# A change to a kernel

A Trainium2 kernel in Tile. Each change is traced through the code before it is run; then its result is given, and at the end why.

## The inputs

From the reference program:

~~~python
D_MODEL = 1024
BATCH = 1
SEQ = 512
DEPTH = 1
D_FF = 2816
A_WIDTH = 512
A_GROUPS = 8
A_GROUP_DIM = A_WIDTH // A_GROUPS
CHUNK = 128
B_HEADS = 8
B_QK_DIM = 64
B_V_DIM = 2 * B_QK_DIM
B_WIDTH = B_HEADS * B_V_DIM
ROPE_THETA = 500000.0
ROT_DIM = B_QK_DIM // 4
Q_BLOCK = 128
NORM_EPS = 1e-6
LN_EPS = 1e-5
COL_SIZES = (D_MODEL, D_MODEL, 2 * A_WIDTH,
             B_HEADS * 2 * B_QK_DIM, B_HEADS * 2 * B_QK_DIM, B_WIDTH)
IN_COLS = sum(COL_SIZES)
COL_SPLITS = tuple(int(c) for c in np.cumsum(COL_SIZES)[:-1])
_first_inputs = first_inputs
_narrow_inputs = first_inputs
D_SSM = 512
SSM_GROUP = 16
N_SSM_GROUPS = D_SSM // SSM_GROUP
SSM_STATE = 64
D_ATTN = D_MODEL - D_SSM
HEAD_DIM = 64
N_Q_HEADS = D_ATTN // HEAD_DIM
N_KV_HEADS = 2
Q_PER_KV = N_Q_HEADS // N_KV_HEADS
KV_DIM = N_KV_HEADS * HEAD_DIM
D_IN = D_SSM + D_ATTN + 2 * KV_DIM
WINDOW = 128
BLOCK = 128
N_BUCKETS = 32
MAX_DISTANCE = 128
CONV_WIDTH = 3
N_MOD = 6
EPS = 1e-6
NEG_INF = -1e30
def setup_inputs(seed=0):
    out = dict(first_inputs(seed))
    for name, value in second_inputs(seed + 1).items():
        if name != "x":
            out[name + "_2"] = value
    return out
def setup_inputs(seed=0):
    import zlib
    import numpy as np
    out = dict(_drawn_inputs(seed))
    spreads = {}
    factors = {'a_ln_gain': 4.415,
     'a_ln_bias': 4.485,
     'b_lambda_q1': 53.12,
     'norm1_w_2': 4.799,
     'lam_re_2': 64.0,
     'lam_im_2': 38.496,
     'log_dt_2': 45.56,
     'ssm_b_re_2': 48.976,
     'ssm_b_im_2': 52.64,
     'ssm_c_re_2': 53.52,
     'ssm_c_im_2': 51.296,
     'b_glu_2': 8.0,
     'q_norm_w_2': 8.0,
     'k_norm_w_2': 8.0,
     'sinks_2': 189.535,
     'out_norm_ssm_2': 6.604,
     'out_norm_attn_2': 6.439,
     'norm2_w_2': 4.353,
     'conv_b_2': 8.0}
    for name, (base, spread) in spreads.items():
        noise = np.random.default_rng([zlib.crc32(name.encode()), seed]).standard_normal(out[name].shape)
        drawn = base * np.exp(spread * noise) if base else spread * noise
        out[name] = jnp.asarray(drawn.astype(out[name].dtype))
    for name, factor in factors.items():
        out[name] = (out[name] * factor).astype(out[name].dtype)
    return out
~~~

## The kernel

This version passes the check below. Parts that the changes do not touch are left out, as marked.

~~~python
import math
from collections import deque
from contextlib import ExitStack
import numpy as np
import concourse.bass as bass
import concourse.tile as tile
from concourse import mybir
from concourse._compat import with_exitstack
from concourse.masks import make_identity
F32 = mybir.dt.float32
F32R = mybir.dt.float32r
I32 = mybir.dt.int32
# ... lines 13 to 17 left out
P = 128
S = 512
D = 1024
DFF = 2816
NFF = DFF // P
# ... lines 23 to 43 left out
def hybrid_blocks_kernel(ctx: ExitStack, tc: tile.TileContext, A: dict, out: bass.AP):
    nc = tc.nc
    A = {k: (v[0] if v.shape[0] == 1 and len(v.shape) > 1 else v) for k, v in A.items()}
# ... lines 47 to 50 left out
    rp = ctx.enter_context(tc.tile_pool(name="raw", bufs=3))
    wp = ctx.enter_context(tc.tile_pool(name="split", bufs=3))
# ... lines 53 to 55 left out
    V, SC, G, T = nc.vector, nc.scalar, nc.gpsimd, nc.tensor
    count = [0]
    def nm(s):
        count[0] += 1
        return f"{s}_{count[0]}"
    def slot(d=F32):
        n = nm("a")
        return apool.tile([P, 512], d, tag="a", name=n)
# ... lines 64 to 69 left out
    def const(shape, name, d=F32):
        return cp.tile(shape, d, tag=name, name=name)
    def dram(shape, name):
# ... lines 73 to 78 stand in the diff
            s.left, s.tiles = [], {}
# ... lines 80 to 92 stand in the diff
        def pump(s, most=3):
            while s.nraw < len(s.raws):
                src, (a, b), own = s.raws[s.nraw]
                if own is not None:
                    if s.first[s.nraw] > s.nsplit + own:
# ... lines 98 to 100 left out
                    s.tiles[s.nraw] = t
# ... lines 102 to 105 left out
                n = nm("raw")
                t = rp.tile([P, 2048], F32, tag="raw", name=n)
                v = t[:, : a * b].rearrange("p (a b) -> p a b", b=b)
                if isinstance(src, list):
                    n = a // len(src)
                    for i, part in enumerate(src):
                        nc.sync.dma_start(v[:, i] if n == 1 else v[:, n * i : n * i + n], part)
                else:
                    nc.sync.dma_start(v, src)
# ... lines 115 to 121 stand in the diff
            if any(r not in s.tiles for r in rids):
                s.finish()
            assert all(r in s.tiles for r in rids), (rid, s.nraw, s.live)
            raw = tuple(s.tiles[r] for r in rids) if several else s.tiles[rid]
            if fn is not None:
                fn(raw)
                s.ready[s.nsplit] = None
            else:
                v = view(raw)
                a, b = (4, 256) if isinstance(v, list) else (len(v), 512) if several else v.shape[1:]
                n = nm("w")
                hi = wp.tile([P, 1024], F32R, tag="hi", name=n + "h")
                lo = wp.tile([P, 1024], F32R, tag="lo", name=n + "l")
                hi = hi[:, : a * b].rearrange("p (a b) -> p a b", b=b)
                lo = lo[:, : a * b].rearrange("p (a b) -> p a b", b=b)
                if isinstance(v, list):
                    parts = [(q, *(t[:, :, P * g : P * g + P].rearrange("p k (j h) -> p k j h", j=8) for t in (hi, lo)))
                             for g, q in enumerate(v)]
                elif several:
                    parts = [(q, hi[:, i], lo[:, i]) for i, q in enumerate(v)]
# ... lines 142 to 146 left out
                def rest():
# ... lines 148 to 157 left out
        def used(s, rid):
            for r in rid if isinstance(rid, tuple) else (rid,):
                s.left[r] -= 1
                if s.left[r] == 0:
                    s.live -= s.raws[r][2] is None
                    del s.tiles[r]
            s.pump()
        def finish(s):
            while s.rest:
                s.rest.popleft()()
        def ahead(s, n=2):
            s.finish()
            while s.nsplit < len(s.units):
                have = sum(1 for i in range(s.ntaken, s.nsplit) if s.units[i][2] is None)
                if have >= n:
                    break
                s.split()
        def take(s, keep=2):
            while s.units[s.ntaken][2] is not None:
                if s.ntaken >= s.nsplit:
                    s.split()
                s.ntaken += 1
            if s.ntaken >= s.nsplit:
                s.split()
            s.finish()
# ... lines 183 to 190 stand in the diff
        return w[r0 : r0 + nk * P, c0 : c0 + nc_].rearrange("(k p) c -> p k c", p=P)
    def add_cols(w, c0, ncols, also=None, fillers=None):
        for c in range(c0, c0 + ncols, 256):
            r = ws.raw(kview(w, 0, 8, c, 256), (8, 256))
            for j in range(2):
                ws.unit(r, lambda t, j=j: t[:, :, j * P : (j + 1) * P],
                        also=also and not j and (lambda t, i=(c - c0) // 256: also(t, i)))
            if fillers:
                add_mod(fillers.popleft())
    def add_slab(w, c0, ncols=512, r0=0, nk=8, kpu=2, also=None):
        kpr = 2048 // ncols
        for k in range(0, nk, kpr):
            n = min(kpr, nk - k)
            r = ws.raw(kview(w, r0 + k * P, n, c0, ncols), (n, ncols))
            for j in range(0, n, kpu):
                ws.unit(r, lambda t, j=j: t[:, j : j + kpu, :], also=also and (lambda t, k=k, j=j: also(t[:, j : j + kpu], k + j)))
# ... lines 207 to 221 left out
    def add_pairs(wa, a0, wb, b0, fillers=(), start=False, also=None):
        fillers = deque(fillers)
        for p in range(NFF // 2):
            if start and p == 0:
                for j in range(2):
                    for w, c in ((wa, a0), (wb, b0)):
                        ws.unit(ws.raw(kview(w, 0, 8, c + j * P, P), (8, P)), lambda t: t)
                continue
            ra = ws.raw(kview(wa, 0, 8, a0 + p * 256, 256), (8, 256))
            rb = ws.raw(kview(wb, 0, 8, b0 + p * 256, 256), (8, 256))
            for j in range(2):
                for i, r in enumerate((ra, rb)):
                    ws.unit(r, lambda t, j=j: t[:, :, j * P : (j + 1) * P],
                            also=(lambda t, i=i: also(t, i)) if also and p == 0 and j == 1 else None)
            for _ in range(2):
                if fillers:
                    add_mod(fillers.popleft())
        return fillers
    def add_mod(it):
        cg, k = it
        r = ws.raw(A["w_mod_2"][k * P : (k + 1) * P, cg * 2048 : (cg + 1) * 2048].rearrange("p (a b) -> p a b", b=512), (4, 512))
        ws.unit(r, fn=lambda t, cg=cg, k=k: mod_step(t, cg, k))
    def add_down(w, fillers=()):
        fillers = deque(fillers)
        for r_ in range(2):
            for k in range(0, NFF, 4):
                n = min(4, NFF - k)
                r = ws.raw(kview(w, k * P, n, r_ * 512, 512), (n, 512))
                for j in range(0, n, 2):
                    ws.unit(r, lambda t, j=j: t[:, j : j + 2, :])
                if fillers:
# ... lines 253 to 258 stand in the diff
        def blk(r, c, j0, n):
            return v[r][:, j0 : j0 + n, c * 512 : c * 512 + 512]
        chunks = [(0, 4), (4, 4), (8, 3)]
        units = [(0, j, min(2, JP - j)) for j in range(0, JP, 2)]
        main = []
        for q in ORDER:
            add = {"q1": (0, 1), "q5": (1, 1), "q6": (1, 0)}.get(q)
# ... lines 266 to 281 stand in the diff
                        side_ids[j] = ids
                also = None
                if q == "q3":
                    also = lambda ts, js=js: [nc.gpsimd.dma_start(t, blk(0, 1, i, 1)[:, 0], accum_op=ALU.add) for t, i in zip(ts, js)]
                ws.unit(side_ids[j] if q == "q7" else ids, lambda ts: ts, also=also)
    side_ids = {}
    def pair_order(i):
        return ("q1", "q5", "q6", "q3", "q7", "q2", "q4") if i else ("q1", "q2", "q5", "q6", "q7", "q3", "q4")
    HALF = (NFF - 2) // 2
    GROUPS = HALF // 2
    class Sums:
        def __init__(s, name, w, c0):
            n = HALF * P
            s.blk = {(r, c): w[512 * r : 512 * r + 512, c0 + 2 * P + c * n : c0 + 2 * P + c * n + n] for r in range(2) for c in range(2)}
            s.t = {k: dram([512, n], f"{name}_t{k}") for k in range(1, 5)}
        def of(s, q):
            return {"q1": s.blk[0, 0], "q2": s.blk[1, 0], "q3": s.blk[1, 1], "q4": s.t[4], "q5": s.t[1], "q6": s.t[2], "q7": s.t[3]}[q]
        def phases(s):
            b, t = s.blk, s.t
            for adds, pairs in ((False, ((1, b[0, 0]), (3, b[1, 1]))), (True, ((1, b[0, 1]), (3, b[0, 1]))), (False, ((2, t[1]),)),
                                (True, ((2, b[1, 1]),)), (False, ((4, t[2]),)), (True, ((4, b[1, 0]),))):
                ops = []
                for to, src in pairs:
                    for r in range(0, 512, P):
                        if adds:
                            ops.append(lambda o=t[to][r : r + P], i=src[r : r + P]: nc.gpsimd.dma_start(o, i, accum_op=ALU.add))
                        else:
                            ops.append(lambda o=t[to][r : r + P], i=src[r : r + P]: nc.sync.dma_start(o, i))
                yield ops
    def sums_beside(*sums):
# ... lines 312 to 330 stand in the diff
    w_in = A["w_in"]
    add_cols(w_in, 2048, 512)
    for c0 in (2560, 3072, 3584, 4096, 4608, 5120, 5632):
        add_slab(w_in, c0)
        add_mod(mods.popleft())
    add_mod(mods.popleft())
# ... lines 337 to 339 left out
    add_cols(A["b_w_proj"], 0, 1024, fillers=mods)
    add_cols(A["w_out"], 0, 1024, fillers=mods)
    add_fast_pairs(gate2, A["ffn2_w_gate"], 0, up2, A["ffn2_w_up"], 0, mods)
    assert not mods
    add_down(A["ffn2_w_down"])
    add_slab(A["w_in_2"], 1024, 256, kpu=4, also=lambda v, k: shift_rows("kv", v, k, 0))
    for i in range(2):
        add_slab(A["w_in_2"], 512 + 256 * i, 256, kpu=4, also=lambda v, k, i=i: shift_rows(("q", i), v, k, 0))
    add_cols(A["w_in_2"], 0, 512, also=lambda v, i: shift_rows(("u", i), v, 0, 0))
    last = add_half(A["w_out_2"], 512, most=3)
# ... lines 350 to 356 stand in the diff
        ws.finish()
        for _ in range(n):
            while sides:
# ... lines 360 to 362 left out
                except StopIteration:
                    sides.popleft()
    def drain():
        while sides:
            tick()
# ... lines 368 to 384 left out
    def load_cols(specs, name, eng=nc.gpsimd):
        rows = slot()
        at, n = {}, 0
        for key, src, r, halves in specs:
# ... lines 389 to 417 left out
    first = load_cols([("ffn1_norm", rows_of("ffn1_norm"), 8, False)], "colsN", nc.sync)
# ... lines 419 to 426 left out
        for _ in range(n):
# ... lines 428 to 433 left out
    st = {}
    def mm(p, a, b, first, last):
        T.matmul(p, a, b, start=first, stop=last)
# ... lines 437 to 444 left out
    waiting = deque()
    def later(fn):
        waiting.append(fn)
        while len(waiting) > 1:
            waiting.popleft()()
    def flush():
        while waiting:
            waiting.popleft()()
    def sumsq(m, src, scale=1.0, before=None, eng=None):
# ... lines 454 to 457 left out
        SC.activation(q, src, AF.Square, scale=scale)
        def rest():
# ... lines 460 to 464 left out
    def new_x(m, gain, src, to, scale=1.0, eng=None):
        h, l = slot(F32R), slot(F32R)
        SC.activation(h, src, AF.Copy, scale=gain)
        to[0][m], to[1][m] = h, l
# ... lines 469 to 476 left out
        SC.activation(h, src, AF.Copy, scale=scale)
        V.scalar_tensor_tensor(l, src, scale, f32(h), ALU.mult, ALU.subtract)
        return h, l
    def steps(*fns):
        def gen():
            for f in fns:
                f()
                yield
        sides.append(gen())
    def nop():
# ... lines 487 to 510 left out
    def rsqrt_small(dst, src, scale, which=0):
        SC.activation(dst, src, AF.Sqrt, bias=eps_t[:, which : which + 1], scale=scale)
        V.reciprocal(dst, dst)
    def interleaved(pa, pb, wa, wb, hook, after=False):
# ... lines 515 to 526 left out
    def woven_pair(hook):
        wa, wb = ws.take(1), ws.take(1)
# ... lines 529 to 531 left out
    def pair_layer(n, done, ticks, last, begin=0, mid=None):
        for i in range(begin, n):
            if i == n - 1:
                last()
            if i == 0:
                wa = ws.take(0 if mid else 1)
                wb = ws.take(0 if mid else 1)
                pa, pb = ps(), ps()
                interleaved(pa, pb, wa, wb, mid)
                ws.ahead(2)
                tick(ticks)
            else:
                prs = []
                for _ in range(2):
                    w = ws.take()
                    p = ps()
                    for k in range(8):
                        mmw(p, w[0][:, k], w[1][:, k], xh[k], xl[k], k == 0, k == 7)
                        if k == 3:
                            ws.finish()
                            if ticks > 1:
                                tick()
                    prs.append(p)
                    tick(max(1, ticks - 1))
                pa, pb = prs
            done(i, pa, pb)
    def cols_layer(n, done, src_h, src_l, ticks=1, mid=None):
        for i in range(0, n, 2):
            pair = []
            if i == 0:
                wa = ws.take(1)
                wb = ws.take(1)
# ... lines 564 to 585 left out
    def slab_layer(done, ticks=1):
# ... lines 587 to 601 left out
    def half_layer(n, src_h, src_l, done, ticks=1, mid=None):
# ... lines 603 to 619 left out
    class Down:
        def __init__(s, hid):
            s.hid, s.parts = hid, {}
        def start(s):
            s.ahead(0, 0, 2)
        def ahead(s, rnd, k, n):
            for _ in range(n):
                if k >= NFF:
                    rnd, k = rnd + 1, 0
                if rnd < 2 and (rnd, k) not in s.parts:
                    s.parts[rnd, k] = split_act(s.hid[k])
                k += 1
    def down_layer(down, token_major, done, ticks=1):
        parts = down.parts
        for rnd in range(2):
            pt = [ps() for _ in range(4)]
            for u in range(NFF // 2):
                w = ws.take()
                down.ahead(rnd, 2 * u + 2, 4 if u == NFF // 2 - 1 else 2)
                order = [(kk, t) for kk in range(2) for t in range(4)]
                if u == NFF // 2 - 1:
                    order = [(kk, t) for t in range(4) for kk in range(2)]
                for kk, t in order:
                    k = 2 * u + kk
                    h, l = parts[rnd, k]
                    if token_major:
                        mmx(pt[t], h[:, t * P : (t + 1) * P], l[:, t * P : (t + 1) * P], w[0][:, kk], w[1][:, kk],
                            k == 0, k == NFF - 1)
                    else:
                        mmw(pt[t], w[0][:, kk, t * P : (t + 1) * P], w[1][:, kk, t * P : (t + 1) * P], h, l,
                            k == 0, k == NFF - 1)
                    if u == NFF // 2 - 1 and kk == 1:
                        done(rnd, t, pt[t])
                    if (kk, t) == order[3]:
                        ws.finish()
                del parts[rnd, 2 * u], parts[rnd, 2 * u + 1]
                tick(ticks)
    class FastPairs:
# ... lines 658 to 664 stand in the diff
                        10: [lambda: s.cut("q4")]}
        def source(s, q, k):
            t, at = {"q1": (s.x[k], 0), "q2": (s.x[k + 4], 0), "q4": (s.x[k + 4], 1), "q6": (s.x[k], 0), "q7": (s.x[k], 1),
                     "q5": (s.g[k], 1), "q3": (s.g[k], 0)}[q]
            return t[:, 256 * at : 256 * at + 256]
        def cut(s, q):
            for k in range(4):
                src = s.source(q, k)
                p = s.parts[q, k] = slot(F32R)
                SC.activation(p[:, :256], src, AF.Copy)
                s.half.append((p, src))
        def cut_rest(s):
            while s.half:
                p, src = s.half.popleft()
                V.tensor_tensor(p[:, 256:], src, f32(p[:, :256]), ALU.subtract)
# ... lines 680 to 685 left out
        def s2(s, k):
            e = s.x[k][:, :256]
            V.tensor_tensor(e, s.g[k][:, 256:], e, ALU.subtract)
# ... lines 689 to 691 left out
        def run(s, ticks, last):
            at = 0
            for i in range(GROUPS):
                bank, kept = {}, {}
                for q in pair_order(i):
                    for j in range(2):
# ... lines 698 to 700 left out
                        while s.late and s.late[0][0] <= at:
                            s.late.popleft()[1]()
                        small_work = s.beside.pop(at, [])
                        if q == "q2":
                            b = bank["x", j] = ps()
                        elif q in ("q1", "q5"):
                            b = bank["y" if q == "q1" else "z", j] = ps()
                        else:
                            b = bank["z" if q == "q3" else "y", j]
                        fresh = q in ("q1", "q2", "q5")
                        for f in small_work:
                            f()
                        for k in range(4):
                            for a in range(2):
                                p = s.parts[q, k]
                                h, l = p[:, :256], p[:, 256:]
                                wh, wl = w[0][:, 4 * a + k], w[1][:, 4 * a + k]
                                for n, (v, u) in enumerate(((wh, h), (wh, l), (wl, h))):
                                    T.matmul(b[:, 256 * a : 256 * a + 256], v, u, start=fresh and k == 0 and a == 0 and n == 0,
                                             stop=k == 3 and n == 2, skip_group_check=True)
                            if k == 1:
# ... lines 722 to 727 stand in the diff
            while s.late:
                s.late.popleft()[1]()
        def evict(s, at, i, q, j, b, kept):
            m = 2 + 2 * i + j
            def keep(key):
                def f():
                    o = kept[key, j] = slot()
                    SC.copy(o, b)
# ... lines 736 to 748 stand in the diff
                "q7": [out("q5", m + HALF, 1, ALU.subtract, True)], "q4": [last]}[q])
    def ffn(next_gain, ticks, mid=None, fast=None):
        hid = [None] * NFF if fast else []
# ... lines 752 to 757 left out
        def gate_up(i, pg, pu):
# ... lines 759 to 765 left out
            while held:
                gate_up_1(*held.pop(0))
        def gate_up_1(pg, pu):
# ... lines 769 to 771 left out
            SC.activation(g, g, AF.Silu)
            V.tensor_tensor(u, pu, r, ALU.mult)
            V.tensor_tensor(u, u, g, ALU.mult)
            hid.append(u)
        def first(k):
# ... lines 777 to 782 left out
        def normed(k):
            xn[k] = slot()
            V.scalar_tensor_tensor(xn[k], x[k], C[fast][:, k : k + 1], st["r"], ALU.mult, ALU.mult)
            if k == 3:
                layer.cut("q1")
            if k == 1:
# ... lines 789 to 795 stand in the diff
            SC.activation(o, t[:, :256], AF.Silu)
            def rest():
                V.tensor_tensor(o, t[:, 256:], o, ALU.mult)
            return rest
        down = Down(hid)
        if fast:
            xn = [None] * 8
            layer = FastPairs(xn, halves)
            pairs = [woven_pair(first), woven_pair(normed)]
            tick()
            def scaled(t):
                V.tensor_tensor(t[0], t[0], r, ALU.mult)
                SC.activation(t[0], t[0], AF.Silu)
                V.tensor_tensor(t[1], t[1], r, ALU.mult)
            r = st["r"]
            steps(*[nop] * 16)
            for i in range(2):
                t = [slot(), slot()]
                for o, p in zip(t, pairs[i]):
# ... lines 815 to 825 stand in the diff
        def done(rnd, t, p):
            m = 4 * rnd + t
            if m == 4:
                warm_sqrt()
            n = slot()
            V.scalar_tensor_tensor(n, p, 0.5, x[m], ALU.mult, ALU.add)
            x[m] = n
            new_x(m, C[next_gain][:, m : m + 1], n, (xh, xl))
            if m == 7:
                flush()
        down_layer(down, False, done)
# ... lines 837 to 842 left out
    def sin_cos(sin, cos, a):
        SC.activation(sin, a, AF.Sin)
        SC.activation(cos, a, AF.Abs)
        SC.activation(cos, cos, AF.Sin, scale=-1.0, bias=halfpi)
    E = {}
# ... lines 848 to 871 left out
        for key, g in (("q", gq), ("k", gk)):
# ... lines 873 to 918 left out
        for half in range(2):
# ... lines 920 to 922 left out
        for half in range(2):
# ... lines 924 to 943 left out
    def prep_cols():
# ... lines 945 to 955 left out
        cb = A["conv_b_2"].rearrange("(k p) -> k p", p=P)
# ... lines 957 to 960 left out
        for _ in range(16):
# ... lines 962 to 973 left out
    def prep_bias():
        rb = slot()
# ... lines 976 to 984 left out
        for b, lo, hi in t5_runs():
# ... lines 986 to 1078 left out
        for half in range(2):
# ... lines 1080 to 1187 left out
    modT = const([P, 48], "modT")
# ... lines 1189 to 1238 left out
    def shift_rows(key, v, k0, c, pool=True):
        if not pool:
            a = part[key] = slot()
            for k in range(8):
                if k:
                    V.scalar_tensor_tensor(a[:, 0:256], v[:, k], modT[:, c + k : c + k + 1], a[:, 0:256], ALU.mult, ALU.add)
                else:
                    V.tensor_scalar(a[:, 0:256], v[:, k], modT[:, c : c + 1], None, ALU.mult)
            return
        for k in range(k0, k0 + v.shape[1], 2):
            b = slot()
            G.tensor_tensor(b.rearrange("p (k c) -> p k c", c=256), v[:, k - k0 : k - k0 + 2],
                            modT[:, c + k : c + k + 2].unsqueeze(2).broadcast_to([P, 2, 256]), ALU.mult)
            if k == 0:
                part[key] = b
            else:
                G.tensor_tensor(part[key], part[key], b, ALU.add)
        if k == 6:
            G.tensor_tensor(part[key][:, 0:256], part[key][:, 0:256], part[key][:, 256:512], ALU.add)
# ... lines 1258 to 1269 left out
        SC.activation(xh[m], p, AF.Copy, scale=gain)
# ... lines 1271 to 1301 left out
    drain()
# ... lines 1303 to 1324 left out
        SC.activation(v, p, AF.Gelu, scale=rc[:, t : t + 1])
# ... lines 1326 to 1356 left out
    def qk_slab(which, half):
# ... lines 1358 to 1360 left out
        def done(t, p):
            z, q = slot(), slot()
            SC.activation(z, p, AF.Copy, scale=rc[:, t : t + 1])
            SC.activation(q, z, AF.Square)
            later(lambda: V.tensor_reduce(ssq[:, t], q.rearrange("p (h d) -> p h d", d=64), AX.X, ALU.add))
            zs.append(z)
# ... lines 1367 to 1376 left out
        def trans():
            dst = qT if which == "q" else kT
            col = E["gv"][:, 0:1] if which == "q" else E["gv"][:, 1:2]
# ... lines 1380 to 1409 left out
    for half in range(2):
        for h in range(4):
            vh[4 * half + h] = slot()
        def done(t, p, half=half):
            for h in range(4):
                o = vh[4 * half + h][:, t * P : (t + 1) * P]
                i = p[:, h * P : (h + 1) * P]
                if h % 2:
                    SC.activation(o, i, AF.Copy, scale=rc[:, t : t + 1])
                else:
                    V.tensor_scalar(o, i, rc[:, t : t + 1], None, ALU.mult)
        slab_layer(done, 2)
    drain()
# ... lines 1423 to 1499 left out
        for _, h in fin:
            finish(h)
            outs.append((0, h))
        for _ in range(4):
# ... lines 1504 to 1511 left out
    def gate(lst):
        def done(i, p):
            g = slot()
            V.tensor_tensor(g, p, r, ALU.mult)
            SC.activation(g, g, AF.Tanh, scale=0.5)
            lst.append(g)
        return done
# ... lines 1519 to 1522 left out
    cols_layer(8, gate(gb), xh, xl, 2)
    mh, ml = [None] * 8, [None] * 8
    def done_b(i, p):
# ... lines 1526 to 1528 left out
        SC.activation(h, gb[i], AF.Copy)
# ... lines 1530 to 1533 left out
    cols_layer(8, done_b, ybh, ybl, mid=lambda k: tick() if k < 7 else drain())
# ... lines 1535 to 1540 left out
        new_x(i, C["ffn2_norm"][:, i : i + 1], n, (xh, xl))
        if i == 7:
            flush()
# ... lines 1544 to 1549 stand in the diff
        h = slot()
        V.tensor_tensor(h, x[m], r, ALU.mult)
        a, b, l = slot(F32R), slot(), slot(F32R)
        SC.activation(a, h, AF.Identity, scale=scale[:, m : m + 1], bias=shift[:, m : m + 1])
        if m % 2:
            V.tensor_scalar(b, h, scale[:, m : m + 1], shift[:, m : m + 1], ALU.mult, ALU.add)
        else:
            SC.activation(b, h, AF.Identity, scale=scale[:, m : m + 1], bias=shift[:, m : m + 1])
        later(lambda: V.tensor_tensor(l, b, f32(a), ALU.subtract))
        st["h"][0].append(a)
        st["h"][1].append(l)
    def use_modulated():
        flush()
        xh[:], xl[:] = st["h"]
    u_d = dram([32, 16, 8, 64], "u_d")
    s5 = {}
    def load_s5(key, src, n):
        three = len(src.shape) == 3
        s5[key] = []
# ... lines 1569 to 1575 left out
    def slab256(done, by_k=False, mid=None):
# ... lines 1577 to 1645 left out
    qss, qz, q2 = {}, {}, [None] * 4
    def q_half(half):
        qss[half] = const([P, 4, 4], f"qss{half}")
        qz[half] = [slot(), slot()]
        def done(t, p):
            z = qz[half][t // 2][:, (t % 2) * 256 : (t % 2) * 256 + 256]
            V.scalar_tensor_tensor(z, p[:, 0:256], st["rc"][:, t : t + 1], qs[:, 256 * half : 256 * half + 256], ALU.mult, ALU.add)
            q = slot()
            SC.activation(q[:, 0:256], z, AF.Square)
            later(lambda: V.tensor_reduce(qss[half][:, t], heads_view(q, 4), AX.X, ALU.add))
# ... lines 1656 to 1692 left out
    def sc2(n, i):
        h0 = 4 * (i // 2) + i % 2
        rows = slice(64 * (i % 2), 64 * (i % 2) + 64)
        lo = 0 if n else P
# ... lines 1697 to 1713 left out
    def tr2(n, i):
# ... lines 1715 to 1718 left out
        lo = 0 if n else 1
# ... lines 1720 to 1727 left out
    def pv2(n, i):
# ... lines 1729 to 1732 left out
        lo = 0 if n else 1
# ... lines 1734 to 1773 left out
        for r_, key in ((0, "er"), (1, "ei")):
# ... lines 1775 to 1849 left out
    drain()
# ... lines 1851 to 1853 left out
    drain()
# ... lines 1855 to 1890 left out
    drain()
# ... lines 1892 to 1900 left out
    drain()
# ... lines 1902 to 1905 left out
        SC.activation(t, p, AF.Tanh, scale=0.5, bias=E["hb"][:, i : i + 1])
# ... lines 1907 to 1913 left out
    def done_o3(i, p):
# ... lines 1915 to 1919 left out
        while held:
            i, p = held.pop(0)
            t = slot()
            V.scalar_tensor_tensor(t, p, modT[:, 16 + i : 17 + i], st["rs"], ALU.mult, ALU.mult)
            V.tensor_tensor(t, t, x[i], ALU.add)
            x[i] = t
            new_x(i, E["scale2"][:, i : i + 1], t, (xh, xl), eng=G if i < 6 else V)
# ... lines 1927 to 1935 left out
    def x_tokens(cg, t):
        p = ps()
        for m in range(4):
            T.transpose(p[:, m * P : (m + 1) * P], x[4 * cg + m][:, t * P : (t + 1) * P], ident)
        xt[cg, t] = slot()
# ... lines 1941 to 1962 stand in the diff
        if k == 5:
            ws.finish()
        if k == 6:
            st["r"] = norm_rows(st["rc"])
# ... lines 1967 to 1995 stand in the diff
            V.tensor_tensor(g, e, o, ALU.subtract)
            V.tensor_tensor(e[:, 256:], e[:, :256], e[:, 256:], ALU.subtract)
            V.tensor_tensor(g[:, :256], g[:, 256:], g[:, :256], ALU.subtract)
        def begin(s, n):
            for _ in range(n):
                if not s.todo:
                    return
                q, j = s.todo.popleft()
                t, at = {"q1": (hid[2 * j], 0), "q5": (s.g[j], 1), "q6": (hid[2 * j], 0), "q3": (s.g[j], 0),
                         "q7": (hid[2 * j], 1), "q2": (hid[2 * j + 1], 0), "q4": (hid[2 * j + 1], 1)}[q]
                src = t[:, 256 * at : 256 * at + 256]
                p = slot(F32R)
                SC.activation(p[:, :256], src, AF.Copy)
                s.parts[q, j] = p
                s.half.append((p, src))
        def end(s):
            while s.half:
                p, src = s.half.popleft()
                V.tensor_tensor(p[:, 256:], src, f32(p[:, :256]), ALU.subtract)
        def ahead(s, n):
            s.begin(n)
            s.end()
        def run(s):
            bank = {k: [ps() for _ in range(2)] for k in ("y", "x", "z")}
            kept = {}
            late = deque()
# ... lines 2022 to 2036 left out
            def c12(t):
                o = kept["v"][t]
                V.tensor_tensor(o, bank["z"][t], o, ALU.subtract)
                put(0, t, 1, o)
            def c22(t):
                o = kept["q5"][t]
                V.tensor_tensor(o, o, bank["y"][t], ALU.subtract)
                put(1, t, 1, o)
            def c21(t):
                o = slot()
                V.tensor_tensor(o, bank["y"][t], E["g2"][0], ALU.mult)
                V.tensor_tensor(xt[0, 2 + t], xt[0, 2 + t], o, ALU.add)
            def s2(j):
                e = hid[2 * j][:, :256]
                V.tensor_tensor(e, s.g[j][:, 256:], e, ALU.subtract)
            for q in ORDER:
                b = {"q2": "x", "q4": "x", "q5": "z", "q3": "z"}.get(q, "y")
                if q == "q4":
                    bank["x"] = [ps() for _ in range(2)]
                banks = bank[b]
# ... lines 2057 to 2063 stand in the diff
                            late.popleft()()
                    order = [(i, t) for i in js for t in range(2)]
                    if j + 2 >= JP or (q == "q4" and j + 4 >= JP):
# ... lines 2067 to 2085 stand in the diff
                             "q2": [lambda: c11(0), lambda: c11(1)],
                             "q5": [lambda: keep("q5", "z")],
                             "q6": [lambda: keep("v", "y")],
                             "q3": [lambda: c12(0), lambda: c12(1)],
                             "q7": [lambda: c22(0), lambda: c22(1), lambda: c21(0), lambda: c21(1)],
                             "q4": []}[q])
            for t in range(2):
                o = slot()
                V.tensor_tensor(o, bank["x"][t], E["g2"][0], ALU.mult)
# ... lines 2095 to 2102 stand in the diff
        'b_lambda_q2', 'b_lambda_k2', 'b_subln', 'b_w_proj', 'w_out', 'ffn2_norm', 'ffn2_w_gate', 'ffn2_w_up',
        'ffn2_w_down', 'c_2', 'w_mod_2', 'b_mod_2', 'norm1_w_2', 'w_in_2', 'lam_re_2', 'lam_im_2', 'log_dt_2',
        'ssm_b_re_2', 'ssm_b_im_2', 'ssm_c_re_2', 'ssm_c_im_2', 'ssm_d_2', 'w_glu_2', 'b_glu_2', 'q_norm_w_2',
        'k_norm_w_2', 'rel_bias_2', 'sinks_2', 'out_norm_ssm_2', 'out_norm_attn_2', 'w_out_2', 'norm2_w_2',
        'w_up_2', 'conv_w_2', 'conv_b_2', 'w_down_2']
_OUTS = [((1, 512, 1024), 'float32')]
def kernel(**inputs):
# ... lines 2110 to 2121 left out
    for i, (shape, dtype) in enumerate(_OUTS):
# ... lines 2123 to 2129 left out
~~~

## The check

Each version is built for the chip and then run in the instruction-level simulator with its race detector on. The run must end, and the outputs must be finite and agree with the reference within bounds. A version can fail by a data race, a semaphore race, a deadlock, NaN or inf, wrong values, a read of memory that it has not written, or a refusal by the build. The simulator fills memory that was never written with NaN and refuses most reads of bytes that still belong to an earlier tile. Tile gives a tile its slot at its first write; tiles of one tag take their slots in the order in which the code first writes them, while other ready work may be reordered; a deadlock over slots is found when the kernel is built. The race detector takes semaphore waits and drains, with what follows from them, as order. Queue order serves between TensorE's matmuls and transposes, except in the row-tile case below; on another engine it does not order a compute instruction's write after an earlier compute instruction's read, whatever the distance. It also counts as data races, when nothing orders them, two engines on one PSUM bank and 32-partition quadrant, reads included; two matmuls from different row tiles of one tiling mode into one bank and quadrant; and two Pool instructions in which different Q7 cores both read or both write the same 16 partitions, the cores being counted from each operand's start partition. A wait on an engine's compute instruction covers its earlier compute instructions. Most reads of SBUF or PSUM bytes last written under another tensor's name are refused, padding included.

## Change 1, to the kernel above

~~~diff
--- before.py
+++ after.py
@@ -73,6 +73,11 @@
         return dp.tile(shape, F32, tag=name, name=name)
     def f32(t):
         return t.bitcast(F32)
+    class Tiles:
+        def __init__(s, tiles):
+            s.t = tiles
+        def __getitem__(s, at):
+            return s.t[at[1] // 4][:, at[1] % 4 * P : at[1] % 4 * P + P]
     class Stream:
         def __init__(s):
             s.raws, s.units, s.first = [], [], []
@@ -80,13 +85,16 @@
             s.nraw = s.nsplit = s.ntaken = s.live = 0
             s.ready = {}
             s.rest = deque()
-            s.beside, s.pace = deque(), 1
+            s.beside, s.pace, s.many = deque(), 1, 1
+            s.slow, s.begun = set(), {}
         def raw(s, src, shape, own=None):
             s.raws.append((src, shape, own))
             s.left.append(0)
             s.first.append(len(s.units))
             return len(s.raws) - 1
-        def unit(s, rid, view=None, fn=None, also=None):
+        def unit(s, rid, view=None, fn=None, also=None, slow=False):
+            if slow:
+                s.slow.add(len(s.units))
             s.units.append((rid, view, fn, also))
             for r in rid if isinstance(rid, tuple) else (rid,):
                 s.left[r] += 1
@@ -115,7 +123,24 @@
                 s.tiles[s.nraw] = v
                 s.live += 1
                 s.nraw += 1
+        def begin_slow(s, n):
+            rid, view, _, _ = s.units[n]
+            v = view(s.tiles[rid])
+            hi, lo = [slot(F32R) for _ in range(2)], [slot(F32R) for _ in range(2)]
+            for a in range(2):
+                h, l = (t[a].rearrange("p (k c) -> p k c", c=P) for t in (hi, lo))
+                SC.activation(h, v[:, 4 * a : 4 * a + 4], AF.Copy)
+                SC.activation(l, f32(h), AF.Copy, scale=-1.0)
+                nc.gpsimd.dma_start(l, v[:, 4 * a : 4 * a + 4], accum_op=ALU.add)
+            s.begun[n] = (Tiles(hi), Tiles(lo))
+            s.used(rid)
         def split(s):
+            if s.nsplit in s.slow:
+                if s.nsplit not in s.begun:
+                    s.begin_slow(s.nsplit)
+                s.ready[s.nsplit] = s.begun.pop(s.nsplit)
+                s.nsplit += 1
+                return
             rid, view, fn, also = s.units[s.nsplit]
             several = isinstance(rid, tuple)
             rids = rid if several else (rid,)
@@ -183,8 +208,11 @@
             w = s.ready.pop(s.ntaken)
             s.ntaken += 1
             s.ahead(keep)
-            if s.beside and s.ntaken % s.pace == 0:
-                s.beside.popleft()()
+            if s.nsplit in s.slow and s.nsplit not in s.begun and s.units[s.nsplit][0] in s.tiles:
+                s.begin_slow(s.nsplit)
+            if s.pace and s.ntaken % s.pace == 0:
+                for _ in range(min(s.many, len(s.beside))):
+                    s.beside.popleft()()
             return w
     ws = Stream()
     def kview(w, r0, nk, c0, nc_):
@@ -253,6 +281,7 @@
                     add_mod(fillers.popleft())
         assert not fillers
     JP = NFF // 2
+    JO = (0, 6, 1, 7, 2, 8, 3, 9, 4, 10, 5)
     ORDER = ("q1", "q2", "q5", "q6", "q3", "q7", "q4")
     def add_fast_down(w):
         v = w.rearrange("(j h p) c -> h p j c", h=2, p=P)
@@ -266,16 +295,17 @@
             if q in ("q1", "q5", "q6", "q4"):
                 for ci, (j0, n) in enumerate(chunks):
                     if q == "q1":
-                        main.append(ws.raw(blk(0, 0, j0, n), (n, 512)))
+                        main.append(ws.raw([blk(0, 0, i, 1)[:, 0] for i in JO[j0 : j0 + n]], (n, 512)))
                     for j in range(0, n, 2):
                         m = min(2, n - j)
                         ws.unit(main[ci], lambda t, j=j, m=m: t[:, j : j + m, :],
-                                also=(lambda t, a=add, j0=j0, n=n: nc.gpsimd.dma_start(t, blk(*a, j0, n), accum_op=ALU.add))
+                                also=(lambda t, a=add, j0=j0, n=n: [
+                                    nc.gpsimd.dma_start(t[:, i], blk(*a, JO[j0 + i], 1)[:, 0], accum_op=ALU.add) for i in range(n)])
                                 if add and j + m == n else None)
                 continue
             r, c = (1, 0) if q == "q2" else (1, 1)
             for j in range(0, JP, 2):
-                js = range(j, min(j + 2, JP))
+                js = JO[j : j + 2]
                 if q != "q7":
                     ids = tuple(ws.raw(blk(r, c, i, 1)[:, 0], (1, 512), 8 if q == "q2" else 12) for i in js)
                     if q == "q3":
@@ -312,19 +342,20 @@
         for ops in zip(*[x.phases() for x in sums]):
             for o in ops:
                 ws.beside.extend(o)
-    def add_fast_pairs(sa, wa, a0, sb, wb, b0, fillers=None):
+    def add_fast_pairs(sa, wa, a0, sb, wb, b0, fillers=None, also=None, slow=()):
         ra, rb = (ws.raw(kview(w, 0, 8, c, 256), (8, 256)) for w, c in ((wa, a0), (wb, b0)))
         for j in range(2):
-            for r in (ra, rb):
-                ws.unit(r, lambda t, j=j: t[:, :, j * P : (j + 1) * P])
+            for n, r in enumerate((ra, rb)):
+                ws.unit(r, lambda t, j=j: t[:, :, j * P : (j + 1) * P], also=(lambda t, n=n: also(t, n)) if also and j else None)
         for i in range(GROUPS):
             for q in pair_order(i):
                 r = ws.raw([kview(x.of(q), 0, 4, 256 * i, 256) for x in (sa, sb)], (8, 256))
                 for j in range(2):
-                    ws.unit(r, lambda t, j=j: t[:, :, j * P : (j + 1) * P])
+                    ws.unit(r, lambda t, j=j: t[:, :, j * P : (j + 1) * P], slow=j == 1 and q in slow)
                 if fillers and i and q in ("q1", "q5"):
                     add_mod(fillers.popleft())
     gate2, up2 = Sums("gate2", A["ffn2_w_gate"], 0), Sums("up2", A["ffn2_w_up"], 0)
+    val2, act2 = Sums("val2", A["w_up_2"], 0), Sums("act2", A["w_up_2"], DFF)
     mods = deque((cg, k) for cg in range(3) for k in range(8))
     add_pairs(A["ffn1_w_gate"], 0, A["ffn1_w_up"], 0, start=True)
     add_down(A["ffn1_w_down"])
@@ -350,7 +381,7 @@
     add_glu(A["w_glu_2"])
     last()
     add_half(A["w_out_2"], 0, mixed=True)
-    add_pairs(A["w_up_2"], 0, A["w_up_2"], DFF, also=lambda v, i: shift_rows(("up", i), v, 0, 24, i))
+    add_fast_pairs(val2, A["w_up_2"], 0, act2, A["w_up_2"], DFF, also=lambda v, i: shift_rows(("up", i), v, 0, 24, i), slow=("q5", "q3", "q2"))
     add_fast_down(A["w_down_2"])
     sides = deque()
     def tick(n=1):
@@ -658,7 +689,7 @@
         def __init__(s, xs, done):
             s.x, s.done = xs, done
             s.parts, s.half, s.g = {}, deque(), [None] * 4
-            s.late = deque()
+            s.late, s.queue = deque(), deque()
             each = lambda f: lambda: [f(k) for k in range(4)]
             s.beside = {0: [lambda: s.cut("q2")], 1: [each(s.diff)], 2: [lambda: s.cut("q5")], 3: [each(s.s3)],
                         4: [each(s.s2), lambda: s.cut("q6")], 6: [lambda: s.cut("q7")], 7: [each(s.s4)], 8: [lambda: s.cut("q3")],
@@ -722,6 +753,8 @@
                                 ws.finish()
                                 s.cut_rest()
                         s.evict(at, i, q, j, b, kept)
+                        if s.queue:
+                            s.queue.popleft()()
                         for _ in range(ticks):
                             tick()
                         at += 1
@@ -736,13 +769,14 @@
                 return f
             def out(key, m, half, op, rev=False):
                 def f():
-                    o = kept[key, j]
-                    V.tensor_tensor(o, *((o, b) if rev else (b, o)), op)
-                    rest = s.done(m, half, o)
-                    s.late.append((at + 2, rest))
+                    rest = s.done(m, half, b, kept[key, j], op, rev)
+                    if rest:
+                        s.late.append((at + 2, rest))
                 return f
             def last():
-                s.late.append((at + 2, s.done(m, 1, b)))
+                rest = s.done(m, 1, b)
+                if rest:
+                    s.late.append((at + 2, rest))
             s.late.extend((at + 1, f) for f in {
                 "q1": [keep("q1")], "q5": [keep("q5")], "q6": [keep("v")],
                 "q2": [out("q1", m, 0, ALU.add)], "q3": [out("v", m + HALF, 0, ALU.subtract)],
@@ -789,7 +823,10 @@
                 ws.finish()
             if k == 6:
                 layer.cut_rest()
-        def halves(m, half, t):
+        def halves(m, half, t, o=None, op=None, rev=False):
+            if o is not None:
+                V.tensor_tensor(o, *((o, t) if rev else (t, o)), op)
+                t = o
             if hid[m] is None:
                 hid[m] = slot()
             o = hid[m][:, 256 * half : 256 * half + 256]
@@ -815,11 +852,14 @@
                     SC.copy(o, p)
                 hid[i] = t[1]
                 steps(lambda t=t: scaled(t), nop, lambda t=t: V.tensor_tensor(t[1], t[1], t[0], ALU.mult))
+            ws.pace = 0
             layer.run(ticks, down.start)
+            ws.pace = 1
         else:
             def started(i, pg, pu):
                 if i == 7:
                     sums_beside(gate2, up2)
+                    sums_beside(val2, act2)
                 gate_up(i, pg, pu)
             pair_layer(NFF, started, ticks, down.start, mid=mid)
             ws.pace = 2
@@ -1544,6 +1584,7 @@
     cols_layer(8, done_o, mh, ml)
     ffn("scale1", 1, fast="ffn2_norm")
     drain()
+    ws.many = 3
     def modulated(m, r, scale, shift):
         if m == 0:
             st["h"] = ([], [])
@@ -1941,22 +1982,27 @@
         SC.copy(xt[cg, t], p)
     hid = [None] * NFF
     def done_up(i, pval, pgate):
-        if i == NFF - 1 and not down.first:
-            down.first.append(lambda: done_up(i, pval, pgate))
-            return
+        for f in conv(i, pval, pgate):
+            f()
+    def conv(i, pval, pgate):
         col = {w: (C[w][:, i : i + 1], C[w][:, i + NFF : i + NFF + 1]) for w in ("w0", "w1", "w2", "cb")}
-        v, g = slot(), slot()
-        SC.activation(g, pgate, AF.Identity, scale=col["w2"][1], bias=col["cb"][1])
-        SC.activation(v, pval, AF.Identity, scale=col["w2"][0], bias=col["cb"][0])
-        V.scalar_tensor_tensor(g[:, 1:], pgate[:, :511], col["w1"][1], g[:, 1:], ALU.mult, ALU.add)
-        V.scalar_tensor_tensor(g[:, 2:], pgate[:, :510], col["w0"][1], g[:, 2:], ALU.mult, ALU.add)
-        SC.activation(g, g, AF.Silu)
-        V.scalar_tensor_tensor(v[:, 1:], pval[:, :511], col["w1"][0], v[:, 1:], ALU.mult, ALU.add)
-        V.scalar_tensor_tensor(v[:, 2:], pval[:, :510], col["w0"][0], v[:, 2:], ALU.mult, ALU.add)
-        V.tensor_tensor(v, v, g, ALU.mult)
-        hid[i] = v
-        if i % 2:
-            down.sums(i // 2)
+        t = {}
+        def gate():
+            g = t["g"] = slot()
+            SC.activation(g, pgate, AF.Identity, scale=col["w2"][1], bias=col["cb"][1])
+            V.scalar_tensor_tensor(g[:, 1:], pgate[:, :511], col["w1"][1], g[:, 1:], ALU.mult, ALU.add)
+            V.scalar_tensor_tensor(g[:, 2:], pgate[:, :510], col["w0"][1], g[:, 2:], ALU.mult, ALU.add)
+            SC.activation(g, g, AF.Silu)
+        def value():
+            v, g = slot(), t["g"]
+            SC.activation(v, pval, AF.Identity, scale=col["w2"][0], bias=col["cb"][0])
+            V.scalar_tensor_tensor(v[:, 1:], pval[:, :511], col["w1"][0], v[:, 1:], ALU.mult, ALU.add)
+            V.scalar_tensor_tensor(v[:, 2:], pval[:, :510], col["w0"][0], v[:, 2:], ALU.mult, ALU.add)
+            V.tensor_tensor(v, v, g, ALU.mult)
+            hid[i] = v
+            if hid[i ^ 1] is not None:
+                down.sums(i // 2)
+        return gate, value
     def beside_first(k):
         if k == 4:
             st["rc"] = norm_begin(soon=True)
@@ -1967,29 +2013,53 @@
     def beside_second(k):
         if k == 1:
             ws.ahead(1)
-        modulated(k, st["r"], E["scale2"], modT[:, 24:32])
+        h, xn[k] = slot(), slot()
+        V.tensor_tensor(h, x[k], st["r"], ALU.mult)
+        SC.activation(xn[k], h, AF.Identity, scale=E["scale2"][:, k : k + 1], bias=modT[:, 24 + k : 25 + k])
+        if k == 4:
+            layer.cut("q1")
         if k == 6:
+            layer.cut_rest()
             pc = ps()
             for i in range(4):
                 mm(pc[:, i : i + 1], part["up", i % 2][:, i // 2 * P : i // 2 * P + P], ones[:, 0:1], True, True)
             st["shifts"] = const([P, 4], "shifts2")
             V.tensor_copy(st["shifts"], pc[:, 0:4])
+    vg = {}
+    def quadrant(m, half, p, o=None, op=None, rev=False):
+        if m not in vg:
+            vg[m] = (slot(), slot())
+        for a, d in enumerate(vg[m]):
+            d, q = d[:, 256 * half : 256 * half + 256], p[:, 256 * a : 256 * a + 256]
+            if o is None:
+                SC.copy(d, q)
+            else:
+                r = o[:, 256 * a : 256 * a + 256]
+                V.tensor_tensor(d, *((r, q) if rev else (q, r)), op)
+        if half:
+            layer.queue.extend(conv(m, *vg.pop(m)))
+    xn = [None] * 8
+    layer = FastPairs(xn, quadrant)
+    while ws.beside:
+        ws.beside.popleft()()
     pairs = [woven_pair(beside_first), woven_pair(beside_second)]
-    use_modulated()
-    def scaled(i):
+    for i in range(2):
         for j, p in enumerate(pairs[i]):
             t = slot()
-            V.tensor_tensor(t, p, st["r"], ALU.mult)
+            SC.copy(t, p)
+            pairs[i][j] = t
+    def scaled(i):
+        for j, t in enumerate(pairs[i]):
+            V.tensor_tensor(t, t, st["r"], ALU.mult)
             SC.activation(t, t, AF.Identity, bias=st["shifts"][:, 2 * i + j : 2 * i + j + 1])
-            pairs[i][j] = t
-    steps(lambda: scaled(0), lambda: scaled(1), nop, lambda: done_up(0, *pairs[0]), nop, lambda: done_up(1, *pairs[1]), nop, *[lambda cg=cg, t=t: x_tokens(cg, t) for cg in range(2) for t in range(4)],
+    steps(*[nop] * 14, lambda: scaled(0), nop, lambda: scaled(1), nop, lambda: done_up(0, *pairs[0]), nop, lambda: done_up(1, *pairs[1]), nop, *[lambda cg=cg, t=t: x_tokens(cg, t) for cg in range(2) for t in range(4)],
           *[lambda i=i: mod_rows(i) for i in range(2)])
     class FastDown:
         def __init__(s):
             s.g = {}
             s.parts = {}
             s.half, s.first = deque(), deque()
-            s.todo = deque((q, j) for q in ORDER for j in range(JP))
+            s.todo = deque((q, j) for q in ORDER for j in JO)
         def sums(s, j):
             e, o = hid[2 * j], hid[2 * j + 1]
             g = s.g[j] = slot()
@@ -2057,7 +2127,7 @@
                 fresh = q in ("q1", "q5", "q2", "q4")
                 for j in range(0, JP, 2):
                     w = ws.take()
-                    js = range(j, min(j + 2, JP))
+                    js = JO[j : j + 2]
                     s.begin(2)
                     for _ in range(2 if q == "q4" else 1):
                         if j >= 2 and late:
@@ -2067,19 +2137,18 @@
                         order = [(i, t) for t in range(2) for i in js]
                     for n, (i, t) in enumerate(order):
                         h, l = (s.parts[q, i][:, 256 * a + t * P : 256 * a + (t + 1) * P] for a in range(2))
-                        wh, wl = w[0][:, i - j], w[1][:, i - j]
+                        wh, wl = w[0][:, js.index(i)], w[1][:, js.index(i)]
                         for a, b, k in ((h, wh, 0), (h, wl, 1), (l, wh, 2)):
-                            T.matmul(banks[t], a, b, start=fresh and i == 0 and k == 0, stop=i == JP - 1 and k == 2,
+                            T.matmul(banks[t], a, b, start=fresh and i == JO[0] and k == 0, stop=i == JO[-1] and k == 2,
                                      skip_group_check=True)
                         if n == min(1, len(order) - 1):
                             ws.finish()
                             s.end()
-                            if s.first:
-                                s.first[0]()
-                                s.first.popleft()
+                            for _ in range(min(2, len(s.first))):
+                                s.first.popleft()()
                             if q in ("q2", "q5") and j < 6:
-                                for i2 in range(j, j + 2):
-                                    s2(i2 if q == "q2" else 6 + i2) if q == "q2" or 6 + i2 < JP else None
+                                for i2 in JO[j : j + 2] if q == "q2" else JO[6 + j : 8 + j]:
+                                    s2(i2)
                     for i in js:
                         del s.parts[q, i]
                 late.extend({"q1": [lambda: keep("q1", "y")],
@@ -2095,8 +2164,9 @@
                 V.tensor_tensor(o, o, xt[0, 2 + t], ALU.add)
                 nc.sync.dma_start(out[(2 + t) * P : (3 + t) * P, :512], o)
     down = FastDown()
-    pair_layer(NFF, done_up, 1, lambda: down.ahead(4), 2)
-    drain()
+    layer.run(1, drain)
+    down.ahead(4)
+    down.first.extend(layer.queue)
     down.run()
 _INS = ['x', 'positions', 'ffn1_norm', 'ffn1_w_gate', 'ffn1_w_up', 'ffn1_w_down', 'mix_norm', 'w_in', 'a_ln_gain',
         'a_ln_bias', 'a_w_s', 'a_b_s', 'a_w_proj', 'b_q_norm', 'b_k_norm', 'b_lambda_q1', 'b_lambda_k1',
~~~

### Trace

1. The hunks, in order.
 - `Tiles` indexes two [P,512] slots as eight 128-column blocks.
 - `Stream` gains `many`, `slow` and `begun`. `begin_slow` takes four tag "a" slots, with two ACT copies and a Pool accumulating DMA per half.
 - `take` gains an early `begin_slow` and a batched `beside`, with `pace` 0 meaning off.
 - `JO` reorders the down projection's row pairs in `add_fast_down`, `todo` and `FastDown.run`.
 - `add_fast_pairs` takes `also` and `slow`. `val2`/`act2` are new DRAM sums, queued behind `gate2`/`up2`.
 - `FastPairs` gains `queue`. `out` and `last` pass the PSUM bank and kept tile to `done`.
 - The second block's up projection moves from `pair_layer` to `FastPairs(xn, quadrant)`, with `conv` split into `gate` and `value`.

2. `Tiles`: `w[0][:, 4 * a + k]` passes `(slice, int)`. For a=1, k=2 the int is 6, giving slot 1, columns 256 to 383. `begin_slow` writes `v[:, 4*a : 4*a+4]` into slot a as (k c) with c=128, so the block matches.

3. `begin_slow`: h = round(v), l = -h by ACT, then the Pool DMA adds v, so l = v - h. The accumulate is issued from GpSimd, which the Trainium skill's DMA page requires for accumulate and for a cast to float32r. Each l is a separate tile and Tile orders ACT write, DMA, then matmul. Is `s.tiles[rid]` present? Slow units are j=1; j=0 of the same raw was split earlier and `left` was 2, so the raw is not deleted. Present.

4. `split` for slow units: `ready` gets the `Tiles` pair and `nsplit` advances, with `begun.pop` preventing a second start. One raw has one slow unit, so about two are begun at once, which is eight slots. The size of `apool` is in left-out lines; no total can be formed.

5. `beside`: per `Sums`, the phases give 8+8+4+4+4+4 = 32 operations, so 64 for each pair of sums. gate2/up2 stand first in the queue, as before. Could `val2_t1` be fetched before it is summed? `while ws.beside: ws.beside.popleft()()` runs before the first `woven_pair`. At that point the raw pool of 3 can hold ra, rb and q1, and q1 reads `blk[0,0]`, not a `t`. The first `t` read is q5's, traced later. Ordered.

6. `Sums` columns: n = 10*128 = 1280, so c0+256+2*1280 = c0+2816. With c0 = 2816 the end is 5632, the width of `w_up_2`. In bounds.

7. `JO` has 11 entries, (0,6,1,7,2,8,3,9,4,10,5). Chunks (0,4), (4,4), (8,3) take JO[0:4], JO[4:8], JO[8:11]; units take JO[j:j+2], last (5,). `run` uses the same `js`, `start` at JO[0]=0 and `stop` at JO[-1]=5. `JO[j:j+2]` for q2 at j=0,2,4 gives 0,6,1,7,2,8; q5 gives JO[6:8], JO[8:10], JO[10:12] = 3,9,4,10,5. All eleven `s2` calls occur, once each.

8. `beside_second`: xn[k] = (x*r)*scale2 + shift. `cut("q1")` at k=4 reads xn[0..3], already written. `cut("q2")` inside `run` reads xn[4..7], written by then. The first two pairs still use xh/xl with `scaled` and the shift sums, so their values are as before.

9. `quadrant` and its halves: for each m, half 0 and half 1 arrive from separate evictions. It writes `d[:, 256*half : ...]` and, `if half:`, runs `layer.queue.extend(conv(m, *vg.pop(m)))`. This assumes half 0 precedes half 1. Does every group deliver them so? In `evict`, m = 2+2i+j. Half 0 of m comes from q2 and half 1 from q4. Half 0 of m+HALF comes from q3 (`out("v", m + HALF, 0, ...)`), and half 1 from q7 (`out("q5", m + HALF, 1, ...)`).

10. A middle group, i=3: order q1, q5, q6, q3, q7, q2, q4. q3 precedes q7 and q2 precedes q4, so both are complete when popped. The last, i=4, is the same.

11. The first group, i=0: `pair_order(0)` gives q1, q2, q5, q6, q7, q3, q4. Steps are q1 0-1, q2 2-3, q5 4-5, q6 6-7, q7 8-9, q3 10-11, q4 12-13. The `beside` table agrees: `cut("q7")` at 6 and `cut("q3")` at 8. So q7 comes before q3.
 - Step 8 (q7, j=0): `late` gets (9, out for m=12, half 1).
 - Step 9: it runs. 12 is not in `vg`, so two fresh slots are made. Only columns 256 to 511 of each are written. `half` is 1, so the pair is popped and conv(12)'s `gate` and `value` go to `queue`.
 - q3 j=0 at step 10 puts its half 0 at step 11. By then 12 has left `vg`, so new slots are made and half 0 lands there, never popped.

12. Does anything write columns 0 to 255 of the popped pair before its use? `conv` holds those very tiles as `pval` and `pgate`. `gate` executes `SC.activation(g, pgate, AF.Identity, ...)` over all 512 columns. No line writes the lower half under that tile, and the replacement pair is a different tile. Even a longer wait in `queue` would not help, since half 0 never reaches this tile. The same happens for m=13 from step 10.

13. Why did the older user survive this order? `halves` creates `hid[m]` on either half and writes each half of it independently, with no pop, so it is order-blind. The new `quadrant` is not.

14. What is in those bytes? Slots of tag "a" have been recycled many times, so columns 0 to 255 hold an earlier tile's data; were the slot fresh they would be NaN from unwritten memory. Either way ACT's read in `gate` for m=12 is of bytes its tile never wrote.

15. Other places: the PSUM banks in `run` are at most six (x, y, z by two), plus one for `x_tokens` or `mod_rows`; evictions are traced before the next `ps()` of that key. `layer.queue` leftovers go to `down.first`, and the missing `hid` entries arrive before q2 and q5 need them, as far as the printed lines show.

16. Weighing: the `vg.pop(m)` fault at i=0 is certain on every schedule and met early in the second block's up projection. The open points, slot count and float32r accumulate, are only possibilities. Forecast: the simulator refuses the read of the half-written `pgate` tile for m=12.

Verdict before the run: it reads memory that it has not written, or goes out of bounds (chance of passing: 4 in 100).

### Result

The version read memory that it had not written, or went out of bounds.

~~~text
RuntimeError: Attempt to read data for sbuf tensor a_2164_13789 (id: 1981) accessed memory that's potentially conflicting with
  - a_2102_13395 (line 63, id: 1919)
~~~

## Trying a fix

Steps 11 and 12 found it: the refused read of a_2164_13789 fits the half-written tile that `gate` reads for m=12, its other bytes still belonging to a_2102_13395. A repair must queue `conv` only once both halves have arrived, whichever comes first.

~~~diff
--- before.py
+++ after.py
@@ -2026,5 +2026,5 @@
             st["shifts"] = const([P, 4], "shifts2")
             V.tensor_copy(st["shifts"], pc[:, 0:4])
-    vg = {}
+    vg, got = {}, set()
     def quadrant(m, half, p, o=None, op=None, rev=False):
         if m not in vg:
@@ -2037,5 +2037,6 @@
                 r = o[:, 256 * a : 256 * a + 256]
                 V.tensor_tensor(d, *((r, q) if rev else (q, r)), op)
-        if half:
+        got.add((m, half))
+        if (m, 1 - half) in got:
             layer.queue.extend(conv(m, *vg.pop(m)))
     xn = [None] * 8
~~~

The second arrival now releases each pair, so at i=0 the convolutions of 12 and 13 follow q3 and read fully written tiles; later groups keep their order. Four slots of tag "a" are held two steps longer, but four stray slots are no longer taken. At the end three entries remain in `queue`, which `down.first` runs in two units. Wrong values that the refused read hid remain possible, as does a slot deadlock; success is likelier. Chance of passing: 77 in 100.

The patched version passed the check.

The pass confirms that consuming on the second arrival is enough for 12 and 13; the patched version was not run on a chip. This cures the fault and keeps the whole change: neither a wait nor a dependency is added by hand. It gives up only the earlier queueing of those two convolutions, which come two steps later. The printed code shows no second place to mend. The forecast's doubts about hidden wrong values and a slot deadlock did not come true.

## Why change 1 failed

The check's text decides the case: most reads of bytes that still belong to an earlier tile are refused, and ACT's read in `gate` is one of them. Before the change `pair_layer` passed `done_up` whole banks for the second block, so no half could be missing. In the first block `halves` has no pop and takes either order. By the code a chip would be harmed: `hid[12]` and `hid[13]` would be computed from stale columns (not run).

The trace in hindsight. The trace's forecast was right; steps 11 and 12 decided it. Two details elsewhere are false, without effect on the verdict. In step 1, only `out` passes the kept tile: `last` calls `s.done(m, 1, b)`. In step 4, `begun.pop` does not prevent a second start: the tests `not in s.begun` do so before the pop, and `s.nsplit += 1` does so after it.

Step 15's clause on the missing `hid` entries holds for q1 as well. The first product in `ORDER` to read them is q1, through `hid[2 * j]`. The last group leaves `hid[10]` and `hid[11]` missing, and q1 reads `hid[10]` at j=5, the eleventh entry of `JO`; `s.first` has emptied by the second unit of q1.

Steps 4 and 15 rested on left-out lines for `apool` and `ps`; step 5's hold on prefetch rested on `pump`, partly left out. The patched version keeps the slow splits and accumulating DMAs, so those open points raise no fault in that check.

To carry over. When a change frees or consumes a buffer on one named half instead of on the second arrival, check every producer order the kernel uses, the special first group included, for the case where that half comes first.
